# A change to a kernel

A Trainium2 kernel in raw Bass. Each change is traced through the code before it is run; then its result is given, and at the end why.

## The inputs

From the reference program:

~~~python
D_MODEL = 1024
BATCH = 1
SEQ = 256
DEPTH = 2
HEAD_DIM = 64
D_MIX = D_MODEL
D_FF = 2752
EPS = 1e-6
NEG_INF = -1e30
BLOCK = 128
CONV_CH = D_MODEL // 2
CONV_WIDTH = 31
SWA_Q_HEADS = (D_MIX - CONV_CH) // HEAD_DIM
SWA_KV_HEADS = 2
SWA_GROUP = SWA_Q_HEADS // SWA_KV_HEADS
SWA_WINDOW = 128
EVEN_IN = 2 * CONV_CH + (SWA_Q_HEADS + 2 * SWA_KV_HEADS) * HEAD_DIM
DIL_HEADS = 8
DIL_PAIRS = ((128, 1), (512, 4), (2048, 16))
POOL_CH = D_MIX - DIL_HEADS * HEAD_DIM
POOL_SIZES = (2, 4, 8, 16)
POOL_GROUP = POOL_CH // len(POOL_SIZES)
ODD_IN = 3 * DIL_HEADS * HEAD_DIM + POOL_CH
N_EVEN = (DEPTH + 1) // 2
N_ODD = DEPTH // 2
CTX_LEN = 256
GRID_W = 64
ROPE_THETA = 10000.0
NEG_INF_2 = -1e30
NA_HEADS = 8
NA_WIN_H = 8
NA_WIN_W = 16
DIFF_HEADS = 4
DIFF_QK_DIM = 64
DIFF_V_DIM = 128
DENSE_BLOCK = 128
SWA_Q_HEADS_2 = 16
SWA_KV_HEADS_2 = 4
SWA_BLOCK = 128
PEER_HEADS = 8
PEER_NKEYS = 128
PEER_EXPERTS = PEER_NKEYS * PEER_NKEYS
PEER_QDIM = 256
PEER_TOPK = 16
def setup_inputs(seed=0):
    out = dict(first_inputs(seed))
    for name, value in second_inputs(seed + 1).items():
        if name != "x":
            out[name + "_2"] = value
    return out
def setup_inputs(seed=0):
    import zlib
    import numpy as np
    out = dict(_drawn_inputs(seed))
    spreads = {}
    factors = {'ev_conv_b': 2.997,
     'ev_ln_b': 5.692,
     'ev_q_norm_g': 7.985,
     'ev_k_norm_g': 8.0,
     'ev_sinks': 8.0,
     'od_q_norm_g': 8.0,
     'od_k_norm_g': 8.0,
     'b_mod_2': 3.36,
     'norm1_g_2': 7.694,
     'norm2_g_2': 5.63,
     'na_rpb_2': 8.0,
     'diff_lambda_2': 6.382,
     'diff_subln_g_2': 7.201,
     'swa_sink_2': 8.0}
    for name, (base, spread) in spreads.items():
        noise = np.random.default_rng([zlib.crc32(name.encode()), seed]).standard_normal(out[name].shape)
        drawn = base * np.exp(spread * noise) if base else spread * noise
        out[name] = __import__('jax').numpy.asarray(drawn.astype(out[name].dtype))
    for name, factor in factors.items():
        out[name] = (out[name] * factor).astype(out[name].dtype)
    return out
~~~

## The kernel

This version passes the check below. Parts that the changes do not touch are left out, as marked.

~~~python
from contextlib import ExitStack
from dataclasses import dataclass
import numpy as np
import concourse.bass as bass
from concourse import mybir
F32 = mybir.dt.float32
F32R = mybir.dt.float32r
BF16 = mybir.dt.bfloat16
U32 = mybir.dt.uint32
ACT = mybir.ActivationFunctionType
ALU = mybir.AluOpType
AX = mybir.AxisListType.X
P = 128
D = 1024
KD = D // P
T = 256
# ... lines 17 to 19 left out
EPS = 1e-6
# ... lines 21 to 23 left out
CC = 4
POOLS = (2, 4, 8, 16)
NKEYS = 128
HEADS = 8
# ... lines 28 to 32 left out
AT_H = BIG - 4 * KD * T
AT_STAT = BIG - 2 * KD * T
VEC = {}
# ... lines 36 to 86 left out
    count = np.stack([1.0 / np.minimum(t + 1, w).astype(np.float32) for w in POOLS]).astype(np.float32)
    return con, np.ascontiguousarray(masks).reshape(4, P, 2 * T), np.ascontiguousarray(
        np.broadcast_to(count, (P, CC, T)))
SEMAPHORES = (
    "x_settled", "x_rounded", "tile_done", "tile_hi", "tile_lo", "input_hi", "shifted", "squares", "squares_summed", "mean_square", "inverse_mean", "rstd", "normed", "silu_done", "pair_scaled",
    "hidden_product", "hidden_hi", "hidden_ready", "sums_complete", "product_taken", "token_product", "halves_swapped", "times_sin", "times_cos",
    "masks_ready", "scores_done", "bias_added", "row_max", "shift_ready", "exp_done", "sink_shifted", "sink_exp",
    "row_total", "inverse_total", "maps_combined", "probs_turned", "probs_moved", "probs_moved_too", "mixed_done",
# ... lines 95 to 101 stand in the diff
    def __init__(self, sem, start):
        self.sem, self.base = sem, start
    def after(self, n):
        return n + self.base
    def ends(self, n):
        self.base += n
class Core:
    def __init__(self, nc, stack):
        self.nc, self.stack, self.named = nc, stack, {}
        sb = lambda name, shape, dt=F32: stack.enter_context(nc.sbuf_tensor(name, shape, dt))
        at_big = -(-nc.sbuf_base // 32) * 32
        self.big = sb("big", [P, BIG])
        self.ring = sb("ring", [P, RING, D])
# ... lines 115 to 117 left out
        self.parts = [sb("h_parts", [P, 2, KD, T], F32R),
                      nc.alloc_sbuf_tensor_at("h_parts_ctx", [P, 2, KD, T], F32R, offset=end)]
# ... lines 120 to 122 left out
        self.ctx = sb("ctx_t", [P, KD, T])
        self.vec = sb("vec", [P, VECS])
        self.con = sb("con", [P, CONS])
        self.ones = sb("ones", [P, P])
        self.zeros = sb("zeros", [P, P], BF16)
        self.mods = sb("mods", [P, 2, 6 * KD, 2])
        self.neg_sinks = sb("neg_sinks", [P, 24])
        self.lam = sb("neg_lam", [P, 8])
# ... lines 131 to 136 stand in the diff
        self.act_store = nc.dram_tensor("act_store", (NKEYS, P, T), F32, kind="Internal").ap()
        self.ps = stack.enter_context(nc.psum_tensor("banks", [P, 8, 512], F32))
        for name in SEMAPHORES:
            self.named[name] = Count(stack.enter_context(nc.semaphore(name)), CREDIT)
        self.loaded = [self.dma(f"tile_loaded_{s}") for s in range(RING)]
        self.ring_at = 0
        self.act_stored = [self.dma(f"act_stored_{s}") for s in range(RING)]
        self.act_loaded = [self.dma(f"act_loaded_{s}") for s in range(RING)]
    def of_both(self, rest, c):
        first = (rest * KD + c) * T
        return self.met[:, :, first:first + T]
    def stream(self, s):
        return self.met[:, s, 0:2 * KD * T].rearrange("p (a c t) -> p a c t", a=2, c=KD)
    def count(self, name):
        return self.named[name]
# ... lines 152 to 155 left out
    def v(self, name, first=0, n=None):
        o, w = VEC[name]
        return self.vec[:, o + first:o + (w if n is None else first + n)]
# ... lines 159 to 163 left out
    def c_in_row(self, c, g):
        first = VEC["lam"][0] + 32 * c + 8 - 2 * g
# ... lines 166 to 188 left out
    def slot(self, j):
        return (self.ring_at + j) % RING
    def fetch(self, sp, j, turns, src):
        done = self.count("tile_done")
        sp.wait_ge(done.sem, turns * RING + done.after(j - RING + 1))
        sp.dma_start(self.ring[:, self.slot(j)], src).then_inc(self.loaded[self.slot(j)].sem, 16)
    def split_hi(self, act, j, turns=0, n=None, freed=None):
        done, n = self.count("tile_done"), j if n is None else n
        self.arrived(act, j, turns)
        act.wait_ge(done.sem, turns * RING + done.after(j - 1 if freed is None else freed + 1))
        self.nc.scalar.activation(self.hi[:, n % 2], self.ring[:, self.slot(j)], ACT.Copy).then_inc(self.count("tile_hi").sem, 1)
    def split_lo(self, dve, j, turns=0, n=None):
        hi, lo, n = self.count("tile_hi"), self.count("tile_lo"), j if n is None else n
        dve.wait_ge(hi.sem, turns * RING + hi.after(n + 1))
        self.nc.vector.tensor_tensor(self.lo[:, self.slot(j)], self.ring[:, self.slot(j)], self.hi[:, n % 2].bitcast(F32),
                                     ALU.subtract).then_inc(lo.sem, 1)
    def three(self, pe, j, turns, terms, opens, n=None):
        hi, lo, last, n = self.count("tile_hi"), self.count("tile_lo"), len(terms) - 1, j if n is None else n
        pe.wait_ge(hi.sem, turns * RING + hi.after(n + 1))
# ... lines 208 to 211 left out
        pe.wait_ge(lo.sem, turns * RING + lo.after(n + 1))
        for m, (out, c, b_hi, b_lo) in enumerate(terms):
            ins = self.nc.tensor.matmul(out, self.lo[:, self.slot(j), c * P:(c + 1) * P], b_hi, start=False,
                                        stop=opens and m == last)
        return ins
    def two(self, pe, j, turns, terms, b_hi, b_both):
        hi, lo = self.count("tile_hi"), self.count("tile_lo")
        pe.wait_ge(hi.sem, turns * RING + hi.after(j + 1))
        for out, c in terms:
            self.nc.tensor.matmul(out, self.hi[:, j % 2, c * P:(c + 1) * P], b_both, start=False, stop=False)
        pe.wait_ge(lo.sem, turns * RING + lo.after(j + 1))
        for out, c in terms:
            ins = self.nc.tensor.matmul(out[:, 0:T], self.lo[:, self.slot(j), c * P:(c + 1) * P], b_hi, start=False, stop=False)
        return ins
    def two_by_chunk(self, pe, j, terms, b_hi, b_both, summed):
        hi, lo = self.count("tile_hi"), self.count("tile_lo")
        pe.wait_ge(hi.sem, hi.after(j + 1))
        pe.wait_ge(lo.sem, lo.after(j + 1))
        for out, c in terms:
            self.nc.tensor.matmul(out, self.hi[:, j % 2, c * P:(c + 1) * P], b_both, start=False, stop=False)
            self.nc.tensor.matmul(out[:, 0:T], self.lo[:, self.slot(j), c * P:(c + 1) * P], b_hi, start=False,
                                  stop=True).then_inc(summed.sem, 1)
    def three_by_pairs(self, pe, j, terms, summed, done):
# ... lines 235 to 237 left out
        for m in range(0, len(terms), 2):
            for q, (out, c, b_hi, b_lo) in enumerate(terms[m:m + 2]):
# ... lines 240 to 242 left out
                ins = self.nc.tensor.matmul(out, self.lo[:, self.slot(j), c * P:(c + 1) * P], b_hi, start=False, stop=q == 1)
            ins.then_inc(summed.sem, 1)
        self.nc.tensor.matmul(self.ps[:, 6, 0:P], self.zeros[:], self.finite()[:, 0:P], start=True, stop=True).then_inc(done.sem, 1)
    def arrived(self, eng, j, turns=0):
        s = self.loaded[self.slot(j)]
        eng.wait_ge(s.sem, turns * 16 + s.after(16 * (j // RING + 1)))
    def ring_ends(self, n, split=None):
        split = n if split is None else split
# ... lines 251 to 262 left out
def round_x(k, c, part, gain):
    settled, rounded = k.count("x_settled"), k.count("x_rounded")
    k.nc.scalar.activation(k.parts[part][:, 0, c], k.x[:, c], ACT.Copy, scale=gain[:, c:c + 1]).then_inc(rounded.sem, 1)
def rest_of_x(k, dve, c, part, gain):
    rounded = k.count("x_rounded")
# ... lines 268 to 273 left out
def sum_squares(k, pe, c, bank=7):
# ... lines 275 to 277 left out
def invert_mean(k, dve, bank=7):
# ... lines 279 to 361 left out
def project(k, tiles, nt, dst, gain, hx, beside, later=()):
    nc, L = k.nc, 2
    done, taken, rstd, tables = k.count("tile_done"), k.count("product_taken"), k.count("rstd"), k.dma("tables_loaded")
# ... lines 365 to 410 left out
def mix_out(k, tiles, gain, ahead):
    nc = k.nc
    done, settled, squares = k.count("tile_done"), k.count("x_settled"), k.count("squares")
# ... lines 414 to 458 left out
def split_input(k, src, dst, ahead=()):
# ... lines 460 to 484 left out
def swiglu(k, a, n, groups, part, gain, ahead):
    nc, G, L = k.nc, len(groups), RING * len(groups)
    done, scaled, silus, hidden, rounded, ready, summed, modded, copied, turned, taken, rstd, settled = map(k.count, (
# ... lines 488 to 490 left out
    gate, up, down = a.ffn_gate[n], a.ffn_up[n], a.ffn_down[n]
    silu, hid, both, parts, h = k.region(0, 2, T), k.region(2 * T, 2, T), k.region(4 * T, 2, 2, T), k.hid, k.parts[part]
    inverse = inverse_norm(k).unsqueeze(1).to_broadcast([P, 2, T])
    acc = k.ps[:, 0:4].rearrange("p b (c t) -> p (b c) t", t=T)
    mods, bias = k.mods[:].rearrange("p l n m -> p (l n) m"), k.v("b_mod")
# ... lines 496 to 662 left out
def linear(k, tiles, nt, streams, dst=None, add=(), beside=(), ahead=(), narrow=0, rotated=0, scratch=0):
    nc = k.nc
    done, taken, tables = k.count("tile_done"), k.count("product_taken"), k.dma("tables_loaded")
# ... lines 666 to 668 left out
        turns = (nt - first) // RING if nt > 2 * RING and not narrow and not rotated else 0
# ... lines 670 to 775 left out
def head_norm(k, buf, parts, scratch, size=HD):
    nc, tiles = k.nc, buf.shape[1]
    pairs = -(-tiles // 2)
    squares, summed, mean, inverse, rstd, spread = map(k.count, (
        "squares", "squares_summed", "mean_square", "inverse_mean", "rstd", "inverse_spread"))
# ... lines 781 to 838 left out
def pairs_of(groups, shared, q, keys, v, out, width, diff=False, hard=False, soft=None, bias=None, sink=None, causal=False):
# ... lines 840 to 843 left out
def attention(k, pairs, scratch, mask=None):
    nc, NT, n = k.nc, T // P, len(pairs)
# ... lines 846 to 874 left out
    with nc.Block() as block:
# ... lines 876 to 935 left out
        def _(dve):
# ... lines 937 to 955 left out
            def invert(p):
# ... lines 957 to 966 left out
                if x.diff:
# ... lines 968 to 971 left out
                    one, other = pr[:, p % 2, 0, 0:x.nk], pr[:, p % 2, 1, 0:x.nk]
# ... lines 973 to 1039 left out
def convolve(k, a, val, gate, cat, scratch):
    nc, W, SLOTS, G = k.nc, CONV_W, 16, len(MODS_CONVOLVE)
    sig, glued, tap, made, turned_in, moved, mean, centred, squares, summed, var, inverse, rstd, normed = map(k.count, (
# ... lines 1043 to 1054 left out
    mods, bias = k.mods[:].rearrange("p l n m -> p (l n) m"), k.v("b_mod")
    C = CC * P
    with nc.Block() as block:
# ... lines 1058 to 1120 left out
        def _(dve):
# ... lines 1122 to 1126 left out
            for w in range(W):
                for m, c in enumerate(on_dve):
                    dve.wait_ge(tap.sem, tap.after(CC if w == 0 else CC + len(on_dve) * (w - 1) + m + 1))
                    x, g = u[:, c, w:w + T], taps[:, c, w:w + 1]
                    if w == 0:
                        ins = nc.vector.tensor_scalar(acc[:, c], x, g, k.v("conv_b", c, 1), ALU.mult, ALU.add)
                    else:
                        ins = nc.vector.scalar_tensor_tensor(acc[:, c], x, g, acc[:, c], ALU.mult, ALU.add)
# ... lines 1135 to 1149 left out
            for g in range(G):
                at = MODS_CONVOLVE[g] * RING
# ... lines 1152 to 1164 left out
def pool(k, a, u, counts, weights, cat, scratch):
    nc = k.nc
    summed, averaged, pooled, product = map(k.count, ("window_sum", "window_mean", "pooled", "pool_product"))
    pad = 8
    w = k.region(scratch, 2 * CC, pad + T)
    with nc.Block() as block:
        @block.vector
        def _(dve):
# ... lines 1173 to 1175 left out
            at = [0] * CC
# ... lines 1177 to 1207 left out
MODS_CONVOLVE = range(5, 9)
MODS_FFN = (range(0, 5), range(9, 14), range(14, 19), range(19, 24))
def modulation(k, layer):
    nc = k.nc
    with nc.Block() as block:
        @block.vector
        def _(dve):
            for which, name in enumerate(("norm1", "norm2")):
                at = (1 + 3 * which) * KD
# ... lines 1217 to 1219 left out
def mod_norms(k, layer, which, streams, ahead):
    nc, H, S = k.nc, KD // 2, len(streams)
    dst = [k.parts[0]] if S == 1 else [k.stream(m) for m in range(S)]
    squares, summed, mean, inverse, rstd, scaled, rounded = map(k.count, (
        "squares", "squares_summed", "mean_square", "inverse_mean", "rstd", "normed", "input_hi"))
    at = AT_H - KD * T
    sq, t, stat = k.region(AT_H, S * KD, T), k.region(at - KD * T, S * KD, T), k.region(at - KD * T - 6 * T, 3 * S, T)
    stat = stat.rearrange("p (s f) t -> p s f t", s=S)
    src = [(k.x, k.ctx)[m] for m in streams]
    gain = [k.gains[:, layer, which, m] for m in streams]
    shift = [k.mods[:, layer, 3 * which * KD:(3 * which + 1) * KD, m] for m in streams]
    with nc.Block() as block:
# ... lines 1232 to 1236 left out
        def _(act):
# ... lines 1238 to 1245 left out
            for m in range(S):
                for c in range(KD):
                    act.wait_ge(scaled.sem, scaled.after(m * KD + c + 1))
                    nc.scalar.activation(dst[m][:, 0, c], t[:, m * KD + c], ACT.Identity,
                                         bias=shift[m][:, c:c + 1]).then_inc(rounded.sem, 1)
# ... lines 1251 to 1254 left out
        def _(pe):
            k.idle_products(2, 2)
            for m in range(S):
# ... lines 1258 to 1260 left out
                last.then_inc(summed.sem, 1)
            for n in range(S * KD):
                pe.wait_ge(scaled.sem, scaled.after(n + 1))
                k.idle_products(2, 3)
        @block.vector
        def _(dve):
            def rest(n):
                m, c = n // KD, n % KD
                dve.wait_ge(rounded.sem, rounded.after(n + 1))
                nc.vector.scalar_tensor_tensor(dst[m][:, 1, c], t[:, n], shift[m][:, c:c + 1],
                                               dst[m][:, 0, c].bitcast(F32), ALU.add, ALU.subtract)
            def invert(m):
                dve.wait_ge(summed.sem, summed.after(m + 1))
                nc.vector.tensor_scalar(stat[:, m, 0], k.ps[:, m, 0:T], 1.0 / D, EPS, ALU.mult, ALU.add).then_inc(mean.sem, 1)
                dve.wait_ge(mean.sem, mean.after(m + 1))
                nc.vector.reciprocal(stat[:, m, 1], stat[:, m, 0]).then_inc(inverse.sem, 1)
            invert(0)
            for n in range(S * KD):
# ... lines 1279 to 1283 left out
                nc.vector.scalar_tensor_tensor(t[:, n], src[m][:, c], gain[m][:, c:c + 1], stat[:, m, 2],
                                               ALU.mult, ALU.mult).then_inc(scaled.sem, 1)
# ... lines 1286 to 1294 left out
def values(k, tiles, cols, dst, ahead):
    nc, nt, B = k.nc, len(tiles), min(cols, 512)
    per, N, H = D // cols, 2 * T // P, cols // B
    done, product = k.count("tile_done"), k.count("token_product")
    with nc.Block() as block:
# ... lines 1300 to 1306 left out
        def _(pe):
# ... lines 1308 to 1317 left out
            for j in range(nt):
                pe.wait_ge(hi.sem, hi.after(j + 1))
                if j < nt - 1:
# ... lines 1321 to 1329 left out
                    last.then_inc(done.sem, 1)
# ... lines 1331 to 1346 left out
        def _(dve):
            for j in range(nt):
                k.split_lo(dve, j)
            for n in range(1, N * H, 2):
                dve.wait_ge(product.sem, product.after(n + 1))
                nc.vector.tensor_copy(dst(n // H, n % H), k.ps[:, n, 0:B])
    product.ends(N * H)
    k.ring_ends(nt)
# ... lines 1355 to 1365 stand in the diff
    cand, cand_left = k.region(14336, NT * HEADS, 256), k.region(18432, NT * HEADS, 256)
    pick = [k.region(22528, NT * P, 16), k.region(14336, NT * P, 16)]
    o = 26624
    sv, si, sif = k.region(o, NT * HP, 16), k.region(o + 512, NT * HP, 16).bitcast(U32), k.region(o + 1024, NT * HP, 16)
# ... lines 1370 to 1374 left out
    wsum = k.region(o + 3840, 2, NT * HEADS)
    FINAL = (11, 17, 20)
    done, acted, scored, moved, top, pairs, after, exps, transposed, picked = map(k.count, (
        "tile_done", "gelu_done", "key_scores", "key_scores_moved", "top_step", "pair_scores", "pick_step", "weight_exp",
# ... lines 1379 to 1384 stand in the diff
    sides = sif.rearrange("p (n two) b -> p n two b", two=2)
    by_block = s.rearrange("p (t r) n -> p t r n", t=NT)
    marks = k.scratch[:].bitcast(BF16).rearrange("p (r m a n t) -> p r m a n t", r=2, m=4, a=2, t=2)
    keys_in_twos = k.c("twos").bitcast(BF16).rearrange("p (n t) -> p n t", t=2).unsqueeze(1).to_broadcast([P, 4, NKEYS, 2])
    pairs_of_picks = k.picks[:].rearrange("p s m (a t) -> p s m a t", t=2)
    rests = k.scratch[:, 0:2 * T].rearrange("p (r s t) -> p r s t", r=2, t=B)
# ... lines 1391 to 1399 stand in the diff
            def act_load(r, i, free, e):
                sp.wait_ge(weighted.sem, i * R + weighted.after(free))
                sp.dma_start(act_in[:, r], k.act_store[e]).then_inc(k.act_loaded[r].sem, 16)
            for j in range(R, Q + R):
                k.fetch(sp, j, 0, wq[j] if j < Q else u[j - Q])
                if j == R + 1:
                    sp.dma_start(keys, a.peer_k[layer]).then_inc(tables.sem, 16)
            for e in range(N):
# ... lines 1408 to 1410 left out
                sp.dma_start(k.act_store[e], k.acts[:, e % R]).then_inc(k.act_stored[e % R].sem, 16)
                if e == NS + STEPS + GATES_LAG:
                    sp.wait_ge(product.sem, product.after(STEPS))
                    for r in range(R):
                        sp.wait_ge(k.act_stored[r].sem, k.act_stored[r].after(16))
                        act_load(r, 0, 0, r)
            for r in range(R):
                sp.wait_ge(k.act_stored[r].sem, k.act_stored[r].after(16 * (N // R)))
            with sp.Fori(0, turns) as i:
# ... lines 1420 to 1425 stand in the diff
                    sp.wait_ge(normed.sem, normed.after(2 * n + 2))
                    sp.dma_start(k.out[:, c], k.x[:, c]).then_inc(stored.sem, 16)
                sp.wait_ge(stored.sem, stored.after(16 * (KD // 2)))
        @block.tensor
# ... lines 1430 to 1435 stand in the diff
                pe.wait_ge(taken.sem, taken.after(2 * p + 2))
# ... lines 1437 to 1442 stand in the diff
                                                q[:, 2 * p + m, t * P:(t + 1) * P], keys[:, 2 * p + m], start=True, stop=True)
# ... lines 1444 to 1454 stand in the diff
                                                marks[:, n % 2, m, t // 2, :, t % 2], start=m == 0, stop=m == 3)
# ... lines 1456 to 1462 stand in the diff
                else:
                    rise(j - Q)
# ... lines 1465 to 1470 stand in the diff
                    src = chosen[:, w, t * P:(t + 1) * P] if w < 2 else \
                        weight[:, t * HEADS:(t + 1) * HEADS].rearrange("p h n -> p (h n)")
                    nc.tensor.transpose(k.ps[:, 6 + w // 2, w % 2 * T + t * P:w % 2 * T + (t + 1) * P], src,
                                        k.c("ident")).then_inc(transposed.sem, 1)
            for e in range(NS, N):
# ... lines 1476 to 1479 left out
                if 0 <= e - NS - GATES_LAG < STEPS:
                    gates(e - NS - GATES_LAG)
            pe.wait_ge(acted.sem, acted.after(N))
            k.open_banks((4, 5))
# ... lines 1484 to 1495 stand in the diff
                    sum_squares(k, pe, c - 2, 0)
            if finish is not None:
                sum_squares(k, pe, KD - 2, 0)
# ... lines 1499 to 1506 stand in the diff
                                        both_halves[:, n, 0].unsqueeze(2).to_broadcast([P, 16, 16]),
# ... lines 1508 to 1514 stand in the diff
                k.split_lo(dve, tile)
                tile += 1
            def spend(columns):
                nonlocal spent
# ... lines 1519 to 1522 left out
            def sixteen(rows, src, rest, values, places, arrive):
                nonlocal count
                first, width, many = count, src.shape[2], len(rows)
                for n in rows:
                    arrive(n)
                    nc.vector.max(values[:, n, 0:8], src[:, n]).then_inc(top.sem, 1)
                    spend(width)
                for i, n in enumerate(rows):
                    dve.wait_ge(top.sem, top.after(first + i + 1))
                    nc.vector.max_index(places[:, n, 0:8], values[:, n, 0:8], src[:, n])
                    nc.vector.match_replace(rest[:, n], values[:, n, 0:8], src[:, n], -3e38).then_inc(top.sem, 1)
                    spend(2 * width + 300)
                for i, n in enumerate(rows):
                    dve.wait_ge(top.sem, top.after(first + many + i + 1))
                    nc.vector.max(values[:, n, 8:16], rest[:, n]).then_inc(top.sem, 1)
                    spend(width)
                for i, n in enumerate(rows):
                    dve.wait_ge(top.sem, top.after(first + 2 * many + i + 1))
# ... lines 1541 to 1549 left out
            def choose(w, base):
                for t in range(NT):
# ... lines 1552 to 1558 left out
                    nc.vector.tensor_tensor(four, four, sides[:, heads, w].unsqueeze(2).to_broadcast([P, HEADS, 16, 16]),
                                            ALU.mult).then_inc(after.sem, 1)
# ... lines 1561 to 1566 left out
            def mark(n):
# ... lines 1568 to 1573 left out
                nc.vector.tensor_tensor(marks[:, n % 2, 0:2], marks[:, n % 2, 3:4].to_broadcast([P, 2, 2, NKEYS, 2]),
                                        of[:, 2:4].unsqueeze(3).to_broadcast([P, 2, 2, NKEYS, 2]),
                                        ALU.mult).then_inc(marked.sem, 1)
                dve.wait_ge(marked.sem, marked.after(2 * n + 2))
                nc.vector.tensor_tensor(marks[:, n % 2, 3], marks[:, n % 2, 3],
                                        of[:, 4].unsqueeze(2).to_broadcast([P, 2, NKEYS, 2]),
                                        ALU.mult).then_inc(marks_weighted.sem, 1)
            def part_weights():
                turned = k.ps[:, 7, 0:T].rearrange("p (s t) -> p s t", t=B)
                dve.wait_ge(picked.sem, picked.after(3))
                nc.vector.tensor_tensor(rests[:, 0], turned, k.picks[:, :, 2], ALU.subtract).then_inc(parted.sem, 1)
# ... lines 1585 to 1587 left out
                nc.vector.tensor_tensor(rests[:, 1], rests[:, 0], k.picks[:, :, 3], ALU.subtract).then_inc(parted.sem, 1)
                dve.wait_ge(parted.sem, parted.after(3))
                nc.vector.tensor_copy(k.picks[:, :, 4], rests[:, 1]).then_inc(parted.sem, 1)
                dve.wait_ge(parted.sem, parted.after(4))
            def weigh(r, i, e, free):
# ... lines 1593 to 1611 stand in the diff
            dve.wait_ge(top.sem, top.after(count))
            nc.vector.tensor_copy(sif, si).then_inc(after.sem, 1)
            sixteen([t * HEADS + p for p in range(HEADS) for t in range(NT)], cand, cand_left, fv, fi,
                    lambda n: dve.wait_ge(pairs.sem, pairs.after(NT * (n % HEADS) + n // HEADS + 1)))
# ... lines 1616 to 1619 left out
            nc.vector.tensor_tensor(weight, fv, fv[:, :, 0:1].to_broadcast([P, NT * HEADS, 16]),
                                    ALU.subtract).then_inc(after.sem, 1)
            exp_under = tile
# ... lines 1623 to 1630 left out
            dve.wait_ge(after.sem, after.after(18))
            nc.vector.reciprocal(wsum[:, 1], wsum[:, 0]).then_inc(after.sem, 1)
# ... lines 1633 to 1638 stand in the diff
            for n in range(N - NS):
                if n < STEPS:
                    mark(n)
# ... lines 1642 to 1662 stand in the diff
                dve.wait_ge(rstd.sem, rstd.after(1))
                for c in range(KD):
                    nc.vector.scalar_tensor_tensor(k.x[:, c], k.x[:, c], finish[:, c:c + 1], inverse_norm(k),
                                                   ALU.mult, ALU.mult).then_inc(normed.sem, 1)
        @block.scalar
        def _(act):
# ... lines 1669 to 1676 left out
            for j in range(Q):
                k.split_hi(act, j + 2)
                act.wait_ge(done.sem, done.after(j + 1))
                nc.scalar.activation(q[:, j], k.ps[:, j % R, 0:T], ACT.Copy).then_inc(taken.sem, 1)
                move(j)
            for e in range(N):
                k.split_hi(act, Q + e + 2)
                act.wait_ge(done.sem, done.after(Q + e + 1))
                act.wait_ge(k.act_stored[e % R].sem, k.act_stored[e % R].after(16 * (e // R)))
                nc.scalar.activation(k.acts[:, e % R], k.ps[:, 4 + e % 2, 0:T], ACT.Gelu).then_inc(acted.sem, 1)
                move(Q + e)
# ... lines 1688 to 1693 stand in the diff
                        nc.scalar.activation(k.picks[:, :, w],
                                             k.ps[:, 6 + w // 2, w % 2 * T:w % 2 * T + T].rearrange("p (s t) -> p s t", t=B),
                                             ACT.Copy).then_inc(picked.sem, 1)
                n = e - NS - GATES_LAG
                if 0 <= n < STEPS:
                    act.wait_ge(product.sem, product.after(n + 1))
                    nc.scalar.activation(G[:, :, n * B:(n + 1) * B], k.ps[:, n % R].rearrange("p (t n) -> p n t", t=B),
                                         ACT.Copy).then_inc(kept.sem, 1)
# ... lines 1702 to 1709 stand in the diff
                    square_x(k, c, 1)
                root_of_inverse(k, act)
    for c in (acted, weighted, rounded, ready):
        c.ends(N)
# ... lines 1714 to 1723 left out
    top.ends(4 * NT * HP + 4 * NT * HEADS)
    after.ends(20)
    pairs.ends(NT * HEADS)
    exps.ends(1)
# ... lines 1728 to 1738 stand in the diff
        normed.ends(KD)
        stored.ends(16 * (KD // 2))
def first(tiles):
    return [tiles[j] for j in range(RING)]
# ... lines 1743 to 1786 left out
def even_mixer(k, a):
# ... lines 1788 to 1790 left out
    v_na, v_diff, mask, more = k.region(12288, 4, 512), k.region(14336, 4, 512), k.region(16384, 2, T), 16896
# ... lines 1792 to 1795 left out
    attention(k, pairs_of(4, 1, proj[:, 8:12, x_], proj[:, 12:16], v_na, cat[:, 0:4, x_], 2 * T, hard=True, bias=a.na_bias)
              + pairs_of(4, 1, proj[:, 8:12, c_], proj[:, 12:16, c_], v_na[:, 2:4], cat[:, 0:4, c_], T)
              + pairs_of(4, 1, proj[:, 0:4, x_], proj[:, 4:8], v_diff, cat[:, 4:8, x_], 2 * T, diff=True)
              + pairs_of(4, 1, proj[:, 0:4, c_], proj[:, 4:8, c_], v_diff[:, 2:4], cat[:, 4:8, c_], T, diff=True), more, mask)
    head_norm(k, cat[:, 4:8].rearrange("p n (a t) -> p (n a) t", t=T), 8 * [k.lam[:, 6:7]], more, P)
# ... lines 1801 to 1813 stand in the diff
    cat, proj = k.region(0, KD, T), k.region(4096, 10, 2 * T)
    v, mask, more = k.region(12288, 4, T), k.region(16384, 2, T), 16896
# ... lines 1816 to 1818 left out
    attention(k, pairs_of(8, 4, proj[:, 0:8, 0:T], proj[:, 8:10], v, cat, 2 * T, hard=True,
                          sink=(k.v("swa_sink"), k.neg_sinks[:, 8:24])), more, mask)
# ... lines 1821 to 1827 stand in the diff
    with ExitStack() as stack:
        k = Core(nc, stack)
# ... lines 1830 to 1852 left out
def layouts(i):
# ... lines 1854 to 1861 left out
    two = lambda v: np.concatenate([v[0], v[0]])[:, None]
# ... lines 1863 to 1901 left out
    out["peer_q"] = np.stack([_tiles(w) for w in i["peer_wq_2"]])
# ... lines 1903 to 1920 left out
~~~

## The check

Each version is built for the chip and then run in the instruction-level simulator with its race detector on. The run must end, and the outputs must be finite and agree with the reference within bounds. A version can fail by a data race, a semaphore race, a deadlock, NaN or inf, wrong values, a read of memory that it has not written, or a refusal by the build. The simulator fills memory that was never written with NaN and refuses most reads of bytes that still belong to an earlier tile.

## Change 1, to the kernel above

~~~diff
--- before.py
+++ after.py
@@ -95,7 +95,7 @@
     "output_kept", "inverse_spread", "spread_kept", "sigmoid_done", "gated", "tap_added", "diagonal_made", "tap_product", "sums_moved", "channel_mean", "centred", "variance",
     "window_sum", "window_mean", "pooled", "pool_product", "mods_biased", "key_scores", "key_scores_moved",
     "top_step", "pair_scores", "first_keys_marked", "pick_step", "weight_exp", "picks_turned", "weight_parted", "keys_marked", "marks_weighted", "gate_product", "gate_kept",
-    "gelu_done", "expert_weighted", "half_added", "picks_kept", "mod_product", "mod_product_kept", "mod_turned", "mod_kept", "lam_copied", "lam_products", "lam_exps", "lam_ready",
+    "gelu_done", "other_squared", "other_summed", "other_inverted", "other_factor", "chunk_scaled", "chunk_rounded", "expert_weighted", "half_added", "picks_kept", "mod_product", "mod_product_kept", "mod_turned", "mod_kept", "lam_copied", "lam_products", "lam_exps", "lam_ready",
 )
 MASKS = {"window": 0, "dilated": 1, "near": 2, "band": 3}
 class Count:
@@ -131,6 +131,7 @@
         self.gains = sb("gains", [P, 2, 2, 2, KD])
         self.picks = sb("picks", [P, T // 4, 5, 4], BF16)
         self.scratch = sb("scratch", [P, 2048])
+        self.factor = sb("other_rstd", [P, T])
         at_hid = -(-nc.sbuf_base // 32) * 32
         self.hid = sb("hidden_parts", [P, 2, 2, T], F32R)
         self.acts = nc.alloc_sbuf_tensor_at("acts_out", [P, RING, T], F32, offset=at_hid)
@@ -1355,11 +1356,73 @@
     done.ends(-1)
 UNDER_SELECT = 60
 GATES_LAG = 2
-def experts(k, a, layer, q, keys, stream, gate, finish=None):
+EARLY_ADDS = 2
+LATE_ADDS = (2, 3, 6, 7, 4, 5)
+CHUNK_STEP = 3
+@dataclass
+class Norm:
+    src: object
+    gain: object
+    shift: object
+def norm_of(k, layer, which, m):
+    at = 3 * which * KD
+    return Norm((k.x, k.ctx)[m], k.gains[:, layer, which, m], k.mods[:, layer, at:at + KD, m])
+def square_other(k, pool, norm, settled, late):
+    squared = k.count("other_squared")
+    total, one = k.scratch[:, 0:T], k.scratch[:, T:3 * T].rearrange("p (r t) -> p r t", r=2)
+    for c in range(KD):
+        if late and c >= EARLY_ADDS:
+            pool.wait_ge(settled.sem, settled.after(LATE_ADDS.index(c) + 1))
+        to = total if c == 0 else one[:, c % 2]
+        pool.wait_ge(squared.sem, squared.after(2 * c - 3 if c > 2 else 0))
+        k.nc.gpsimd.tensor_tensor(to, norm.src[:, c], norm.src[:, c], ALU.mult).then_inc(squared.sem, 1)
+        if c:
+            pool.wait_ge(squared.sem, squared.after(2 * c))
+            k.nc.gpsimd.tensor_tensor(total, total, one[:, c % 2], ALU.add).then_inc(squared.sem, 1)
+def sum_other(k, pe, bank):
+    squared, summed = k.count("other_squared"), k.count("other_summed")
+    pe.wait_ge(squared.sem, squared.after(2 * KD - 1))
+    k.nc.tensor.matmul(k.ps[:, bank, 0:T], k.ones[:], k.scratch[:, 0:T], start=True, stop=True).then_inc(summed.sem, 1)
+def invert_other(k, dve, bank):
+    summed, inverted = k.count("other_summed"), k.count("other_inverted")
+    dve.wait_ge(summed.sem, summed.after(1))
+    k.nc.vector.tensor_scalar(k.factor[:], k.ps[:, bank, 0:T], 1.0 / D, EPS, ALU.mult, ALU.add).then_inc(inverted.sem, 1)
+    dve.wait_ge(inverted.sem, inverted.after(1))
+    k.nc.vector.reciprocal(k.factor[:], k.factor[:]).then_inc(inverted.sem, 1)
+def root_other(k, act):
+    inverted, factor = k.count("other_inverted"), k.count("other_factor")
+    act.wait_ge(inverted.sem, inverted.after(2))
+    k.nc.scalar.activation(k.factor[:], k.factor[:], ACT.Sqrt).then_inc(factor.sem, 1)
+def scale_chunk(k, dve, norm, c, to):
+    factor, scaled = k.count("other_factor"), k.count("chunk_scaled")
+    if c == 0:
+        dve.wait_ge(factor.sem, factor.after(1))
+    k.nc.vector.scalar_tensor_tensor(to, norm.src[:, c], norm.gain[:, c:c + 1], k.factor[:], ALU.mult,
+                                     ALU.mult).then_inc(scaled.sem, 1)
+def round_chunk(k, act, norm, c, chunk, dst):
+    scaled, rounded = k.count("chunk_scaled"), k.count("chunk_rounded")
+    act.wait_ge(scaled.sem, scaled.after(c + 1))
+    k.nc.scalar.activation(dst[:, 0, c], chunk, ACT.Identity, bias=norm.shift[:, c:c + 1]).then_inc(rounded.sem, 1)
+def rest_of_chunk(k, dve, norm, c, chunk, dst):
+    rounded = k.count("chunk_rounded")
+    dve.wait_ge(rounded.sem, rounded.after(c + 1))
+    return k.nc.vector.scalar_tensor_tensor(dst[:, 1, c], chunk, norm.shift[:, c:c + 1], dst[:, 0, c].bitcast(F32), ALU.add,
+                                            ALU.subtract)
+def other_ends(k):
+    k.count("other_squared").ends(2 * KD - 1)
+    k.count("other_summed").ends(1)
+    k.count("other_inverted").ends(2)
+    k.count("other_factor").ends(1)
+    for name in ("chunk_scaled", "chunk_rounded"):
+        k.count(name).ends(KD)
+def experts(k, a, layer, q, keys, m, pending=None, other=None, following=(), finish=None):
     nc, HP, NT, B, R = k.nc, 2 * HEADS, T // P, 4, RING
     N, NS, STEPS = NKEYS, UNDER_SELECT, T // 4
     Q, LAG = HP, 4
-    wq, u, v, h = a.peer_q[layer], a.peer_u[layer], a.peer_v[layer], k.parts[0]
+    wq, u, v, h, parts = a.peer_q[layer], a.peer_u[layer], a.peer_v[layer], k.parts[0], k.hid
+    streams, gates_of = (k.x, k.ctx), [k.mods[:, layer, 5 * KD:6 * KD, n] for n in range(2)]
+    EARLY, TAIL = EARLY_ADDS, R + (CHUNK_STEP * KD if other is not None else 0)
+    LATE = KD - EARLY if pending is not None else 0
     taken, tables = k.count("product_taken"), k.dma("tables_loaded")
     G = k.region(0, NKEYS, T)
     s, left = k.region(6144, NT * HP, NKEYS), k.region(10240, NT * HP, NKEYS)
@@ -1379,6 +1442,7 @@
         "picks_turned", "picks_kept"))
     marked, marks_weighted, product, kept, parted = map(k.count, (
         "keys_marked", "marks_weighted", "gate_product", "gate_kept", "weight_parted"))
+    inverted = k.count("other_inverted")
     weighted, rounded, ready, summed, added = map(k.count, ("expert_weighted", "hidden_hi", "hidden_ready", "sums_complete",
                                                             "half_added"))
     both_halves = sv.rearrange("p (n two) b -> p n two b", two=2)
@@ -1391,9 +1455,10 @@
     act_in = k.scratch[:, 0:R * T].rearrange("p (r t) -> p r t", r=R)
     hid = k.scratch[:, R * T:(R + 2) * T].rearrange("p (r t) -> p r t", r=2)
     falls = [(k.ps[:, c], c) for c in (0, 1, 2, 3, 6, 7, 4, 5)]
-    turns = N // R - 1
+    turns = (N - TAIL) // R
+    chunk = k.scratch[:, 6 * T:8 * T].rearrange("p (r t) -> p r t", r=2)
     settled, totalled, rstd, normed, stored = k.count("x_settled"), k.count("squares_summed"), k.count("rstd"), k.count("normed"), k.dma("stored")
-    exp_under = 0
+    exp_under, root_under = 0, 0
     with nc.Block() as block:
         @block.sync
         def _(sp):
@@ -1420,6 +1485,15 @@
                 for r in range(R):
                     k.fetch(sp, Q + N + R + r, i, v[:, i * R + (R + r)])
                     act_load(r, i, r + 1, i * R + (R + r))
+            for r in range(TAIL - R):
+                k.fetch(sp, Q + N + R + r, turns, v[:, (turns + 1) * R + r])
+                act_load(r % R, turns, r + 1, (turns + 1) * R + r)
+            for r, tile in enumerate(following):
+                if r < R - 1:
+                    k.fetch(sp, Q + N + TAIL + r, turns, tile)
+                else:
+                    sp.wait_ge(summed.sem, summed.after(KD))
+                    sp.dma_start(k.ring[:, k.slot(r)], tile).then_inc(k.loaded[k.slot(r)].sem, 16)
             if finish is not None:
                 for n in range(KD // 2):
                     c = slice(2 * n, 2 * n + 2)
@@ -1430,6 +1504,8 @@
         def _(pe):
             def query(j):
                 pe.wait_ge(taken.sem, taken.after(j + 1 - R))
+                if pending is not None and EARLY <= j < R:
+                    pe.wait_ge(settled.sem, settled.after(LATE_ADDS.index(j) + 1))
                 k.three(pe, j, 0, [(k.ps[:, j % R, 0:T], c, h[:, 0, c], h[:, 1, c]) for c in range(KD)],
                         True).then_inc(done.sem, 1)
             def score(p):
@@ -1437,6 +1513,8 @@
                 pe.wait_ge(moved.sem, moved.after(p - 1))
                 if p == 0:
                     pe.wait_ge(tables.sem, tables.after(16))
+                if pending is not None and p < 2:
+                    pe.wait_ge(settled.sem, settled.after(LATE_ADDS.index(6 + p) + 1))
                 for t in range(NT):
                     for m in range(2):
                         last = nc.tensor.matmul(k.ps[:, 6 + p % 2, (2 * t + m) * P:(2 * t + m + 1) * P],
@@ -1444,11 +1522,15 @@
                 last.then_inc(scored.sem, 1)
             def rise(e):
                 pe.wait_ge(acted.sem, acted.after(e - 1))
+                if pending is not None and e < 2:
+                    pe.wait_ge(settled.sem, settled.after(LATE_ADDS.index(4 + e) + 1))
                 k.three(pe, Q + e, 0, [(k.ps[:, 4 + e % 2, 0:T], c, h[:, 0, c], h[:, 1, c]) for c in range(KD)],
                         True).then_inc(done.sem, 1)
             def gates(n):
                 pe.wait_ge(marks_weighted.sem, marks_weighted.after(n + 1))
                 pe.wait_ge(kept.sem, kept.after(n + 1 - R))
+                if other is not None and n == 0:
+                    pe.wait_ge(inverted.sem, inverted.after(1))
                 for t in range(B):
                     for m in (0, 1, 3):
                         last = nc.tensor.matmul(k.ps[:, n % R, t * P:(t + 1) * P], marks[:, n % 2, 2, t // 2, :, t % 2],
@@ -1456,7 +1538,7 @@
                 last.then_inc(product.sem, 1)
             def fall(r, i):
                 pe.wait_ge(ready.sem, i * R + ready.after(r + 1))
-                k.two(pe, Q + N + r, i, falls, h[:, 0, r % 2], h[:, 0:2, r % 2]).then_inc(done.sem, 1)
+                k.two(pe, Q + N + r, i, falls, parts[:, r % 2, 0], parts[:, r % 2]).then_inc(done.sem, 1)
             for j in range(Q + NS):
                 if j < Q:
                     query(j)
@@ -1465,6 +1547,9 @@
                 p = (j - LAG + 1) // 2
                 if j % 2 and 0 <= p < HEADS:
                     score(p)
+                if other is not None and j == Q + NS // 2:
+                    pe.wait_ge(taken.sem, taken.after(Q))
+                    sum_other(k, pe, 0)
             for w in range(3):
                 pe.wait_ge(after.sem, after.after(FINAL[w]))
                 for t in range(NT):
@@ -1484,12 +1569,12 @@
             with pe.Fori(0, turns) as i:
                 for r in range(R):
                     fall(r, i)
-            for r in range(R - 1):
+            for r in range(TAIL - 1):
                 fall(r, turns)
             pe.wait_ge(ready.sem, ready.after(N))
-            k.two_by_chunk(pe, Q + 2 * N - 1, sorted(falls, key=lambda f: f[1]), h[:, 0, 1], h[:, 0:2, 1], summed)
-            for c in range(2, KD):
-                pe.wait_ge(added.sem, added.after(c + 1))
+            k.two_by_chunk(pe, Q + 2 * N - 1, sorted(falls, key=lambda f: f[1]), parts[:, 1, 0], parts[:, 1], summed)
+            for c in range(2, KD if not following else 0):
+                pe.wait_ge(added.sem, added.after(LATE + c + 1))
                 if finish is None:
                     k.idle_products(c - 2, 2)
                 else:
@@ -1499,8 +1584,10 @@
                 sum_squares(k, pe, KD - 1, 0).then_inc(totalled.sem, 1)
         @block.gpsimd
         def _(pool):
-            for m in range(NT * HEADS):
-                p, t = m // NT, m % NT
+            if other is not None:
+                square_other(k, pool, other, settled, pending is not None)
+            for i in range(NT * HEADS):
+                p, t = i // NT, i % NT
                 n = t * HEADS + p
                 pool.wait_ge(top.sem, top.after(32 * (p // 2) + 16 + 4 * (p % 2) + 2 * t + 2))
                 nc.gpsimd.tensor_tensor(cand[:, n].rearrange("p (a b) -> p a b", b=16),
@@ -1508,7 +1595,7 @@
                                         both_halves[:, n, 1].unsqueeze(1).to_broadcast([P, 16, 16]), ALU.add).then_inc(pairs.sem, 1)
         @block.vector
         def _(dve):
-            nonlocal exp_under
+            nonlocal exp_under, root_under
             tile, spent, count = 0, 0, 0
             def split():
                 nonlocal tile
@@ -1593,19 +1680,35 @@
                 dve.wait_ge(k.act_loaded[r % R].sem, i * 16 + k.act_loaded[r % R].after(16 * (r // R + 1)))
                 nc.vector.tensor_tensor(hid[:, r % 2], act_in[:, r % R], G[:, e], ALU.mult).then_inc(weighted.sem, 1)
                 dve.wait_ge(weighted.sem, i * R + weighted.after(r + 1))
-                dve.wait_ge(done.sem, i * R + done.after(free))
-                nc.vector.tensor_copy(h[:, 0, r % 2], hid[:, r % 2]).then_inc(rounded.sem, 1)
+                if free:
+                    dve.wait_ge(done.sem, i * R + done.after(free))
+                nc.vector.tensor_copy(parts[:, r % 2, 0], hid[:, r % 2]).then_inc(rounded.sem, 1)
                 dve.wait_ge(rounded.sem, i * R + rounded.after(r + 1))
-                nc.vector.tensor_tensor(h[:, 1, r % 2], hid[:, r % 2], h[:, 0, r % 2].bitcast(F32),
+                nc.vector.tensor_tensor(parts[:, r % 2, 1], hid[:, r % 2], parts[:, r % 2, 0].bitcast(F32),
                                         ALU.subtract).then_inc(ready.sem, 1)
-            def other(c):
-                dve.wait_ge(added.sem, added.after(c + 1))
-                ins = nc.vector.scalar_tensor_tensor(stream[:, c], k.ps[:, c, T:2 * T], gate[:, c:c + 1], stream[:, c],
-                                                     ALU.mult, ALU.add)
-                if finish is not None:
-                    ins.then_inc(settled.sem, 1)
-            split()
-            split()
+            def slots_stored(first):
+                for r in range(first, first + 2):
+                    dve.wait_ge(k.act_stored[r].sem, k.act_stored[r].after(16 * (N // R)))
+            def add(c, which):
+                stream, gate = streams[which], gates_of[which]
+                nc.vector.scalar_tensor_tensor(stream[:, c], k.ps[:, c, 0:T], gate[:, c:c + 1], stream[:, c], ALU.mult,
+                                               ALU.add).then_inc(added.sem, 1)
+            def add_rest(c, n, which):
+                stream, gate = streams[which], gates_of[which]
+                dve.wait_ge(added.sem, added.after(n + 1))
+                nc.vector.scalar_tensor_tensor(stream[:, c], k.ps[:, c, T:2 * T], gate[:, c:c + 1], stream[:, c],
+                                               ALU.mult, ALU.add).then_inc(settled.sem, 1)
+            if pending is None:
+                split()
+                split()
+            else:
+                tile = 1
+                for n, c in enumerate(LATE_ADDS):
+                    add(c, pending)
+                    if n:
+                        add_rest(LATE_ADDS[n - 1], n - 1, pending)
+                    split()
+                add_rest(LATE_ADDS[-1], LATE - 1, pending)
             for b in range(HEADS // 2):
                 sixteen([t * HP + 4 * b + 2 * m + r for m in range(2) for t in range(NT) for r in range(2)], s, left, sv, si,
                         lambda n: scores_of(n % HP // 2))
@@ -1633,6 +1736,9 @@
             dve.wait_ge(after.sem, after.after(19))
             nc.vector.tensor_tensor(weight, weight, wsum[:, 1].unsqueeze(2).to_broadcast([P, NT * HEADS, 16]),
                                     ALU.mult).then_inc(after.sem, 1)
+            if other is not None:
+                invert_other(k, dve, 0)
+            root_under = tile
             while tile < Q + NS + 2:
                 split()
             part_weights()
@@ -1642,21 +1748,30 @@
                 if tile < Q + N:
                     split()
             split()
-            weigh(0, 0, 0, Q + N)
+            slots_stored(0)
+            weigh(0, 0, 0, 0)
+            slots_stored(2)
             with dve.Fori(0, turns) as i:
                 for r in range(R):
                     weigh(r + 1, i, i * R + (r + 1), Q + N + r)
                     k.split_lo(dve, Q + N + r + 1, i)
-            for r in range(R - 1):
+            for r in range(TAIL - 1):
                 weigh(r + 1, turns, turns * R + r + 1, Q + N + r)
                 k.split_lo(dve, Q + N + r + 1, turns)
-            for c in range(KD):
+                c, step = divmod(r, CHUNK_STEP)
+                if other is not None and step == 0 and c < KD:
+                    scale_chunk(k, dve, other, c, chunk[:, c % 2])
+                if other is not None and step == 1 and c < KD:
+                    rest_of_chunk(k, dve, other, c, chunk[:, c % 2], h)
+            if following:
+                k.split_lo(dve, Q + N + TAIL, turns)
+            now = EARLY if following else KD
+            for c in range(now):
                 dve.wait_ge(summed.sem, summed.after(c + 1))
-                nc.vector.scalar_tensor_tensor(stream[:, c], k.ps[:, c, 0:T], gate[:, c:c + 1], stream[:, c], ALU.mult,
-                                               ALU.add).then_inc(added.sem, 1)
+                add(c, m)
                 if c:
-                    other(c - 1)
-            other(KD - 1)
+                    add_rest(c - 1, LATE + c - 1, m)
+            add_rest(now - 1, LATE + now - 1, m)
             if finish is not None:
                 dve.wait_ge(totalled.sem, totalled.after(1))
                 invert_mean(k, dve, 0)
@@ -1688,6 +1803,8 @@
                 if e == exp_under - Q:
                     act.wait_ge(after.sem, after.after(4))
                     nc.scalar.activation(weight, weight, ACT.Exp).then_inc(exps.sem, 1)
+                if other is not None and e == root_under - Q:
+                    root_other(k, act)
                 if e == NS - 1:
                     for w in range(3):
                         act.wait_ge(transposed.sem, transposed.after(3 * NT))
@@ -1702,8 +1819,13 @@
             with act.Fori(0, turns) as i:
                 for r in range(R):
                     k.split_hi(act, Q + N + 2 + r, i)
-            for r in range(2):
+            for r in range(TAIL - 2):
                 k.split_hi(act, Q + N + 2 + r, turns)
+                c, step = divmod(r, CHUNK_STEP)
+                if other is not None and step == 0 and c < KD:
+                    round_chunk(k, act, other, c, chunk[:, c % 2], h)
+            if following:
+                k.split_hi(act, Q + N + TAIL, turns)
             if finish is not None:
                 for c in range(KD):
                     act.wait_ge(settled.sem, settled.after(c + 1))
@@ -1728,11 +1850,13 @@
     transposed.ends(3 * NT)
     picked.ends(3)
     summed.ends(KD)
-    added.ends(KD)
+    added.ends(LATE + (EARLY if following else KD))
+    settled.ends(LATE + (EARLY if following else KD))
+    if other is not None:
+        other_ends(k)
     k.ring_ends(Q + 2 * N)
     done.ends(-1)
     if finish is not None:
-        settled.ends(KD)
         k.count("squares").ends(KD)
         totalled.ends(1)
         rstd_ends(k)
@@ -1801,13 +1925,13 @@
     for m, ahead in ((0, ()), (1, first(a.even_out))):
         split_input(k, cat[:, :, m * T:(m + 1) * T], k.stream(m), ahead)
     linear(k, a.even_out, KD, 2, add=[(s, k.mods[:, 0, 2 * KD:3 * KD, m]) for m, s in enumerate((k.x, k.ctx))])
-def peer(k, a, layer, m, finish=None):
-    mod_norms(k, layer, 1, (m,), first(a.peer_q[layer]))
+def peer(k, a, layer, m, **more):
     q, keys = k.region(0, 2 * HEADS, T), k.region(4096, 2 * HEADS, NKEYS)
-    experts(k, a, layer, q, keys, (k.x, k.ctx)[m], k.mods[:, layer, 5 * KD:6 * KD, m], finish)
+    experts(k, a, layer, q, keys, m, **more)
 def peer_0(k, a):
-    for m in range(2):
-        peer(k, a, 0, m)
+    mod_norms(k, 0, 1, (0,), first(a.peer_q[0]))
+    peer(k, a, 0, 0, other=norm_of(k, 0, 1, 1), following=first(a.peer_q[0]))
+    peer(k, a, 0, 1, pending=0)
 def odd_mixer(k, a):
     modulation(k, 1)
     mod_norms(k, 1, 0, (0, 1), first(a.swa_in))
@@ -1821,7 +1945,8 @@
     split_input(k, cat, k.parts[0], first(a.odd_out))
     linear(k, a.odd_out, KD, 1, add=[(k.x, k.mods[:, 1, 2 * KD:3 * KD, 0])])
 def peer_1(k, a):
-    peer(k, a, 1, 0, k.v("final"))
+    mod_norms(k, 1, 1, (0,), first(a.peer_q[1]))
+    peer(k, a, 1, 0, finish=k.v("final"))
 STAGES = (feed_forward_0, windowed_mixer, feed_forward_1_2, dilated_mixer, feed_forward_3, even_mixer, peer_0,
           odd_mixer, peer_1)
 def program(nc, a, out):
~~~

### Trace

1. The diff, in order.
- SEMAPHORES: six new names, so each gets a `Count`.
- Core: `factor`, 1 KiB per partition.
- Helpers: `Norm`, `square_other` (Pool, scratch 0:3T), `sum_other` (PE, bank 0), `invert_other`, `root_other`, and the chunk trio.
- Set-up: `parts = k.hid`, `TAIL`, `LATE`, `turns`, `chunk` = scratch 6T:8T.
- Sync: a longer tail, then four `following` tiles.
- PE: waits on `settled` and `inverted`, `sum_other` at j == Q+30, falls from `parts`.
- Pool: squares first.
- DVE: late adds, `slots_stored`, chunk work, early adds only when `following`.
- ACT: root, rounding, one more `split_hi`.
- Ends and callers: `added` and `settled` ends; peer_0 drops its second `mod_norms`.

2. Trip counts. `rearrange` of scratch (2048 = 8T) fixes R = 4. With `other`, TAIL = 4 + 24 = 28 and turns = (128-28)//4 = 25. PE does 100 + 27 falls, then the last by chunk: 128. Sync loads v[4..103] in the loop, then v[(26)*4 + r] for r = 0..23, that is 104..127. Act loads per slot: 1 + 25 + 6 = 32; the last `weigh` has r = 27 and waits 25*16 + 16*(27//4+1) = 512 = 32*16. Without `other`, TAIL = 4 and turns = 31, as before. The counts agree.

3. Does `parts` clash with `acts`? `acts` sits at `at_hid`, the bytes of `hid`: parts[:,0] is act slots 0 and 1, parts[:,1] slots 2 and 3. `slots_stored(0)` waits for 32 stores on slots 0 and 1 before `weigh(0,...)`; `slots_stored(2)` comes before `weigh(1,...)`. The Gelu writes precede those stores. The first `weigh` may drop its `done` wait, since it no longer writes `h`. Reuse of parts[:, (r + 1) % 2] by `weigh(r + 1, ...)` waits `done.after(Q + N + r)`, which covers fall r-1. Closed.

4. Scratch over time. Pool writes 0:3T; marks cover all of scratch; later act_in is 0:4T, hid 4T:6T and chunk 6T:8T. The first mark and `part_weights` follow `invert_other` on DVE, which waits `other_summed`, after PE's read, which itself waited for all 15 Pool increments. The act loads wait `product.after(STEPS)`, and `weigh` waits an act load, so the chunk writes follow every read of marks. Closed.

5. Pool counts. Square c brings 2c (1 for c = 0), add c brings 2c+1. At c = 1: one[1], value 2, wait 2, add, 3. At c = 3 the wait is 3, the add that read one[1]. At c = 7 the add brings 15 = 2*KD-1. Only Pool increments it. `other_inverted` takes 2, the factor 1, the chunk counts 8 each, as `other_ends` says.

6. Bank 0. `sum_other` waits `taken.after(Q)`, so ACT has read every query bank. `gates(0)` waits `inverted.after(1)`, after DVE's read. Could PE and DVE deadlock? PE reaches the sum after rise(30), needing lo of tile 46. DVE stops in `invert_other` only after selection, but the body of `spend` is left out. Its name and UNDER_SELECT = 60 suggest about 78 tiles by then; the printed lines do not prove 47. ACT's `root_other` at e = root_under - Q comes after its split of tile e+Q+2, so DVE's earlier splits never wait on it.

7. Chunk pipeline. At r = 3c DVE scales, at r = 3c+1 it waits `rounded`. ACT rounds c after `split_hi(Q+N+2+3c)`, which needs fall 3c, whose hidden parts and lo are already issued. The last are c = 7 at r = 21 and r = 22, within 26 and 27 trips. chunk[c%2] is rewritten at c+2, after `rest_of_chunk(c)` waited ACT's read. `h` is last read by rise(127), and ACT and DVE both pass its `done` first. The formula matches `mod_norms`: gain times rstd, plus the same shift slice; `k.ctx` is unchanged during this block. Closed.

8. `following`. Fetches r = 0, 1, 2 wait done 269, 270, 271; 271 is the total, as the last tile has no `done`. r = 3 waits `summed.after(KD)`, so tile 271's reads of slot 3 are over. ACT's extra hi has n = 172, even, and waits done 100 + 171 = 271, freeing hi[:,0], last read by tile 270. The arrival wait is 25*16 + 44*16 = 69 loads of slot 0, exactly the new one. DVE's lo follows that hi. No cycle: all `weigh` calls precede it.

9. Second block start, pending = 0. Lo of tile 0 exists and `tile = 1`. Adds run 2,3,6,7,4,5, each followed by one split.
- Query 0 and 1 need banks 0 and 1, whose adds were done early.
- Query 2 needs settled 1, given before split 2; query 3 needs settled 2.
- score(0) needs 3 (bank 6), score(1) needs 4 (bank 7).
- rise(0) needs 5, rise(1) needs 6.
- Split 6 needs done 5, that is query(4), behind score(0): settled 3 was given at n = 3. No cycle.
Each wait index counts `add_rest`, which follows `add` of the same chunk, so both halves are read. `scalar_tensor_tensor` has one PSUM input, which is legal.

10. Hi of tile 0 in that block. With hi of tile 0, `tile_hi` is raised 273 times over its base by the end of block one, and `ring_ends(Q + 2 * N)` advances the base, apparently by 272. Printed ACT lines start at `split_hi(act, j + 2)`; whoever splits tiles 0 and 1 stands in left-out lines. If those lines split tile 0 again, hi[:,0] is rewritten while query(0), whose wait is already met, reads it: a race. If `mod_norms` splits hi 0 ahead (left-out lines follow its rounding loop on ACT) and the block splits only tile 1, everything matches, including the single hi added here. The diff treats lo with `tile = 1` and leaves hi untouched, which fits that second reading. It stays open, not a fault on printed lines.

11. Ends. `added` and `settled`: 2 in block one, 6 + 8 = 14 in block two, 8 in the last. Late waits use LATE + c + 1. The final norm's `settled.after(c+1)` has LATE = 0. PE's idle products wait for add(c), issued after `add_rest(c-2)`. Consistent.

12. Weighing. Counts, banks, aliases and cycles close. The riskiest new access is DVE's write into `k.hid` over act slots, closed by `k.act_stored[r].after(16 * (N // R))`. The open points are the hi count at the second block and the split pace before `invert_other`. The forecast is a pass; should it fail, a race on hi[:,0] is the likeliest form.

Verdict before the run: it passes the check (chance of passing: 68 in 100).

### Result

The version passed the check. It also gave the right result on a Trainium2 chip.

## Why change 1 passed

A near version deadlocked:

~~~text
DeadlockException: Deadlock detected!
simulate(): machine quiescent with 48 timeline(s) still parked — deadlock:
  core 0 I-26895: parked on SemWait { wait: SyncWait { sync_type: semaphore, id: 102, ant_name: Some("tile_done"), wait_mode: sem_ge_imm, wait_value: Some(620), wait_reg: None }, receive_overhead_ns: 0 }
  core 0 I-27644: parked on SemWait { wait: SyncWait { sync_type: semaphore, id: 100, ant_name: Some("x_settled"), wait_mode: sem_ge_imm, wait_value: Some(64), wait_reg: None }, receive_overhead_ns: 29 }
[cut]
~~~

From that version to this one (the hunks that bear on the fault; 2 others are left out):

~~~diff
--- before.py
+++ after.py
@@ -1358,4 +1358,5 @@
 GATES_LAG = 2
 EARLY_ADDS = 2
+LATE_ADDS = (2, 3, 6, 7, 4, 5)
 CHUNK_STEP = 3
 @dataclass
@@ -1513,6 +1514,6 @@
                 if p == 0:
                     pe.wait_ge(tables.sem, tables.after(16))
-                    if pending is not None:
-                        pe.wait_ge(settled.sem, settled.after(LATE))
+                if pending is not None and p < 2:
+                    pe.wait_ge(settled.sem, settled.after(LATE_ADDS.index(6 + p) + 1))
                 for t in range(NT):
                     for m in range(2):
@@ -1522,4 +1523,6 @@
             def rise(e):
                 pe.wait_ge(acted.sem, acted.after(e - 1))
+                if pending is not None and e < 2:
+                    pe.wait_ge(settled.sem, settled.after(LATE_ADDS.index(4 + e) + 1))
                 k.three(pe, Q + e, 0, [(k.ps[:, 4 + e % 2, 0:T], c, h[:, 0, c], h[:, 1, c]) for c in range(KD)],
                         True).then_inc(done.sem, 1)
@@ -1701,10 +1704,10 @@
             else:
                 tile = 1
-                for c in range(EARLY, KD):
+                for n, c in enumerate(LATE_ADDS):
                     add(c, pending)
-                    if c > EARLY:
-                        add_rest(c - 1, c - 1 - EARLY, pending)
+                    if n:
+                        add_rest(LATE_ADDS[n - 1], n - 1, pending)
                     split()
-                add_rest(KD - 1, LATE - 1, pending)
+                add_rest(LATE_ADDS[-1], LATE - 1, pending)
             for b in range(HEADS // 2):
                 sixteen([t * HP + 4 * b + 2 * m + r for m in range(2) for t in range(NT) for r in range(2)], s, left, sv, si,
~~~

The weakest place is the second block, where the chunks in banks 2 to 7 are still being added while new queries start. In the near version `score(0)`, which comes right after `query(3)`, waited `settled.after(LATE)`, that is 6. The sixth `settled` comes from the `add_rest` after the loop, behind `split()` of tile 6. That split needs hi of tile 6, and `split_hi` for it waits `done.after(j - 1)`, the fifth `tile_done`, which only `query(4)` gives. `query(4)` stands behind `score(0)` on PE, so the three engines form a cycle. The message fits: one wait parked on `x_settled` at 64, likely PE's, and one on `tile_done` at 620. It names no engine. The second wait's instruction number is below PE's, and the sync part is written before PE's, so it is likely the sync engine's `fetch` of tile 8, which waits `done.after(j - RING + 1)`, the same fifth `tile_done` that ACT's `split_hi` of tile 6 needs.

Here `LATE_ADDS = (2, 3, 6, 7, 4, 5)` empties bank 6 third. `score(0)` waits `LATE_ADDS.index(6 + p) + 1` = 3, given at n = 3 after splits of tiles 1 to 3 only; hi of tile 3 needs two queries. `score(1)` waits 4. Banks 4 and 5 come last, so `rise` has its own waits for 5 and 6; settled 6 now needs `query(4)`, which no longer stands behind it. The rule comes from the code: a wait on PE must not need a split whose hi needs a later product. The run and the chip gave the right result.

The trace in hindsight. The forecast was right. Step 9 decided it: it tied "Split 6 needs done 5, that is query(4), behind score(0)" to settled 3 at n = 3, the very cycle the near version closes. Recounted, TAIL = 28, turns = 25, 271 `tile_done` and 69 loads of slot 0 hold. One reason in step 2 is wrong: the `rearrange` of scratch does not fix R = 4, since it fits other values too; `chunk` at 6T, right above `hid` at R*T to (R+2)*T, only bounds R at 4. The value fits all the printed counts. Step 6 rested on the left-out body of `spend` and a guess of about 78 tiles; step 10 on left-out ACT lines about hi of tile 0. The pass in the simulator with its race detector settles both doubts for this version: no deadlock before `invert_other`, and no race on hi[:,0].

To carry over. When bank drains are moved into the next block and interleaved with tile splits, compute for each PE wait how many splits must precede its increment, and check that the hi of the last such split needs only products issued before that wait.
